# A change to a kernel

A Trainium2 kernel in raw Bass. Each change is traced through the code before it is run; then its result is given, and at the end why.

## The inputs

From the reference program:

~~~python
D_MODEL = 1024
BATCH = 1
SEQ = 256
DEPTH = 1
DEC_BATCH = 8
DEC_SEQ = 4
PAST_LEN = 2048
PAGE_SIZE = 128
D_MIX = D_MODEL
D_RET = D_MIX // 2
D_MOBA = D_MIX - D_RET
RET_HEADS = 4
RET_DK = D_RET // RET_HEADS
RET_DV = D_RET // RET_HEADS
RET_CHUNK = 128
MOBA_HEADS = 8
MOBA_HD = D_MOBA // MOBA_HEADS
MOBA_BLOCK = 256
MOBA_TOPK = 3
MOBA_Q_BLOCK = 64
N_EXPERTS = 32
TOP_K = 4
D_FF = D_MODEL
SWIGLU_LIMIT = 7.0
SWIGLU_ALPHA = 1.702
ROPE_BASE = 10000.0
EPS = 1e-5
D_IN = 4 * D_RET + 3 * D_MOBA
SPLIT_POINTS = (D_RET, 2 * D_RET, 3 * D_RET, 4 * D_RET, 4 * D_RET + D_MOBA, 4 * D_RET + 2 * D_MOBA)
NEG = -1e30
kernel_name = 'hymba_retention_moba_moe_step'
_drawn_inputs = setup_inputs
def setup_inputs(seed: int = 0) -> dict:
    key = jax.random.key(seed)
    ks = jax.random.split(key, 18)
    f32 = jnp.float32
    n_pages = PAST_LEN // PAGE_SIZE
    n_used = DEC_BATCH * n_pages
    n_phys = n_used + n_used // 4
    def nrm(k, shape, s):
        return jax.random.normal(k, shape, f32) * s
    return {
        'x_prompt': nrm(ks[0], (BATCH, SEQ, D_MODEL), 1.0),
        'x_sample': nrm(ks[1], (DEC_BATCH, DEC_SEQ, D_MODEL), 1.0),
        'cache_k': nrm(ks[2], (DEPTH, n_phys, PAGE_SIZE, MOBA_HEADS, MOBA_HD), 1.0),
        'cache_v': nrm(ks[3], (DEPTH, n_phys, PAGE_SIZE, MOBA_HEADS, MOBA_HD), 1.0),
        'state_ret': nrm(ks[4], (DEPTH, DEC_BATCH, RET_HEADS, RET_DK, RET_DV), 0.3),
        'page_table': jax.random.permutation(ks[5], n_phys)[:n_used].reshape(DEC_BATCH, n_pages).astype(jnp.int32),
        'norm1_g': 1.0 + nrm(ks[6], (DEPTH, D_MODEL), 0.02),
        'w_in': nrm(ks[7], (DEPTH, D_MODEL, D_IN), D_MODEL ** -0.5),
        'ret_norm_g': 1.0 + nrm(ks[8], (DEPTH, D_RET), 0.02),
        'w_out': nrm(ks[9], (DEPTH, D_MIX, D_MODEL), D_MIX ** -0.5),
        'norm2_g': 1.0 + nrm(ks[10], (DEPTH, D_MODEL), 0.02),
        'router_w': nrm(ks[11], (DEPTH, D_MODEL, N_EXPERTS), D_MODEL ** -0.5),
        'router_b': nrm(ks[12], (DEPTH, N_EXPERTS), 0.01),
        'w_gate_up': nrm(ks[13], (DEPTH, N_EXPERTS, D_MODEL, 2 * D_FF), D_MODEL ** -0.5),
        'b_gate_up': nrm(ks[14], (DEPTH, N_EXPERTS, 2 * D_FF), 0.01),
        'w_down': nrm(ks[15], (DEPTH, N_EXPERTS, D_FF, D_MODEL), D_FF ** -0.5),
        'b_down': nrm(ks[16], (DEPTH, N_EXPERTS, D_MODEL), 0.01),
        'final_norm_g': 1.0 + nrm(ks[17], (D_MODEL,), 0.02),
    }
def setup_inputs(seed=0):
    import zlib
    import numpy as np
    out = dict(_drawn_inputs(seed))
    spreads = {}
    factors = {'b_gate_up': 8.0, 'b_down': 8.0, 'final_norm_g': 2.853}
    for name, (base, spread) in spreads.items():
        noise = np.random.default_rng([zlib.crc32(name.encode()), seed]).standard_normal(out[name].shape)
        drawn = base * np.exp(spread * noise) if base else spread * noise
        out[name] = __import__('jax').numpy.asarray(drawn.astype(out[name].dtype))
    for name, factor in factors.items():
        out[name] = (out[name] * factor).astype(out[name].dtype)
    return out
~~~

## The kernel

This version passes the check below. Parts that the changes do not touch are left out, as marked.

~~~python
from contextlib import ExitStack
import numpy as np
import concourse.bass as bass
from concourse import mybir
F32 = mybir.dt.float32
I32 = mybir.dt.int32
U32 = mybir.dt.uint32
ALU = mybir.AluOpType
ACT = mybir.ActivationFunctionType
AXX = mybir.AxisListType.X
P = 128
D = 1024
# ... lines 13 to 17 left out
TILES = 3
TOK = LP + NS
COLS = (P, P, NS)
E = 32
# ... lines 22 to 45 left out
def shape_constants():
# ... lines 47 to 89 left out
    valid = np.ones((P, TILES))
    valid[NS:, 2] = 0.0
    put("before8", np.tile(np.tril(np.ones((8, 8)), -1).reshape(1, 64), (P, 1)))
# ... lines 93 to 95 left out
    put("earlier", np.triu(np.ones((P, P)), 1))
    put("ones", np.ones((P, P)))
# ... lines 98 to 126 left out
def build_kernel(nc, t, table, outs):
    with ExitStack() as ctx:
# ... lines 129 to 131 left out
        late_cols = sum(c for _, c in table.values()) - ncols
        WORDS = 53176
        arena = ctx.enter_context(nc.sbuf_tensor("arena", [P, WORDS], F32))
        psum = ctx.enter_context(nc.psum_tensor("psum", [P, 8, 512], F32))
# ... lines 136 to 189 left out
        Q = cur; cur += 3328
# ... lines 191 to 249 left out
        picked = at(Q + 936, TILES, E)
# ... lines 251 to 254 left out
        before = at(Q + 1114, 2, 64)
# ... lines 256 to 266 left out
        iota, earlier, ones = late_const("iota"), late_const("earlier"), late_const("ones")
# ... lines 268 to 310 left out
        wo_full, y_zero, y_ready, y_std, y_rstd, hn_ready = map(sem, (
            "wo_full", "y_zero", "y_ready", "y_std", "y_rstd", "hn_ready"))
        lg_full, d4_ready, e4_ready, gates_ready, rank_full = map(sem, (
            "lg_full", "d4_ready", "e4_ready", "gates_ready", "rank_full"))
# ... lines 315 to 343 left out
        def _(pe):
            A = Ring((0, 1), a_full, a_empty)
            V = Ring((2, 3), d_full, d_empty)
            mm, tr = nc.tensor.matmul, nc.tensor.transpose
# ... lines 348 to 360 left out
            def stay_awake(bank, times):
                for _ in range(times):
                    mm(psum[:, bank, :].rearrange("p (a b) -> p a b", a=4), ident,
                       ident.unsqueeze(1).broadcast_to([P, 4, P]), start=True, stop=True)
            pe.wait_ge(consts_in, 16)
            stay_awake(5, 2)
# ... lines 367 to 372 left out
            for tile in range(2):
                stay_awake(5, 2)
# ... lines 375 to 377 left out
            stay_awake(5, 2)
# ... lines 379 to 382 left out
            def sample_part(b):
# ... lines 384 to 386 left out
                for k in range(KC):
                    for j in range(4):
                        last = mm(psum[NS * j:NS * (j + 1), A.bank(), 0:P],
# ... lines 390 to 392 left out
            def k_unit(u):
# ... lines 394 to 401 left out
                for x in range(4):
                    for c in range(4):
                        last = mm(psum[NS * c:NS * (c + 1), bank, P * (n % 4):P * (n % 4 + 1)],
# ... lines 405 to 407 left out
            def prompt_part(b, tile):
# ... lines 409 to 414 left out
                for k in range(KC):
                    last = mm(psum[:, bank, :], h_t[:, k, tile * P:(tile + 1) * P],
# ... lines 417 to 426 left out
            stay_awake(5, 2)
# ... lines 428 to 444 left out
            for g in range(2):
                for c in range(4):
                    last = mm(psum[NS * c:NS * (c + 1), 5, NS * g:NS * (g + 1)],
# ... lines 448 to 462 left out
            def p_transposes(v):
                g, q = v // 4, v % 4
                pe.wait_ge(probs_ready, g + 1)
                n = transposes(A, [s_raw[:, g, 512 * q + 256 * x + r:512 * q + 256 * (x + 1):2]
                                   for x in range(2) for r in range(2)])
                mark[f"pt{v}"] = (a_full, n)
                return n
            def own_transposes(g):
# ... lines 471 to 474 left out
                for s in range(4):
                    last = mm(psum[NS * s:NS * (s + 1), V.bank(), P:P + 1], ident[:, s::4], sm[:, g, 50:51],
                              start=True, stop=True)
                return V.filled(last)
            def values(v, n_pt, n_own=None):
                g, q = v // 4, v % 4
                pe.wait_ge(a_empty, n_pt)
                if q == 0:
                    pe.wait_ge(s_evac, 8)
                    pe.wait_ge(d_empty, n_own)
                    pe.wait_ge(mvs_ready, 1)
                    for s in range(4):
                        mm(psum[NS * s:NS * (s + 1), 6 + g, :], pt_own[0:NS, g, s::4],
                           mv_s[0:NS, :], start=True, stop=False, skip_group_check=True)
                for x in range(2):
                    n = 2 * v + x
                    pe.wait_ge(v_in[n % 3], 64 * (n // 3 + 1))
                    for r in range(2):
                        for s in range(4):
                            j = 2 * x + r
                            last = mm(psum[NS * s:NS * (s + 1), 6 + g, :],
                                      pt_sb[:, v % 2, j * P + s:(j + 1) * P:4],
                                      v_raw(n)[:, s, 512 * r:512 * (r + 1)], start=False,
                                      stop=q == 3 and j == 3, skip_group_check=True)
                    last.then_inc(v_used, 1)
# ... lines 500 to 508 left out
            pt = p_transposes(0)
            po = own_transposes(0)
            for u in range(6):
                V.wait_empty(pe)
                heads = HEADS0[4 * u:4 * u + 4] if u < 2 else HEADS1[2 * (u - 2):2 * (u - 2) + 2]
                for n, h in enumerate(heads):
                    r = 64 * (h % 2)
                    tile, w = (0, P) if u < 2 else (1, LP)
                    last = mm(psum[:, V.bank(), n * w:(n + 1) * w],
# ... lines 518 to 520 left out
            values(0, pt, po)
            prompt_part(6, 0)
            pt = p_transposes(1)
            values(1, pt)
# ... lines 525 to 528 left out
            pt = p_transposes(2)
            values(2, pt)
# ... lines 531 to 537 left out
            for half, ring in ((0, A), (1, V)):
                ring.wait_empty(pe)
                b = ring.bank()
                for c in range(2):
                    for u in range(2):
# ... lines 543 to 545 left out
                        mm(o[:, 0:P], z[:, 2, 0, 64 * h:64 * (h + 1)], pt_prompt[:, n0, :],
                           start=True, stop=True)
                        mm(o[:, P:LP], z[:, 2, 0, 64 * h:64 * (h + 1)], pt_prompt[:, n1, :],
                           start=True, stop=False)
                        last = mm(o[:, P:LP], z[:, 2, 1, 64 * h:64 * (h + 1)],
# ... lines 551 to 564 left out
            pt = p_transposes(3)
            values(3, pt)
            evacuated(rt)
            sc = []
            for tile in range(3):
# ... lines 570 to 572 left out
                for h in range(RH):
                    last = mm(psum[0:w, V.bank(), h * w:(h + 1) * w], rk_t[:, h, lo:lo + w],
# ... lines 575 to 580 left out
            for tile, ring in ((0, A), (1, V)):
                ring.wait_empty(pe)
                for h in range(RH):
                    last = mm(psum[:, ring.bank(), h * P:(h + 1) * P], k_dec[:, tile, h, :],
# ... lines 585 to 589 left out
            pt = p_transposes(4)
            values(4, pt, po)
            o_transposes(0)
            pt = p_transposes(5)
            def output_part(tile, half, bank, chunks):
                for k in chunks:
                    last = mm(psum[:, bank, :], mix_t[:, k, tile * P:(tile + 1) * P],
# ... lines 597 to 599 left out
            def output_sample(half):
                A.wait_empty(pe)
                for k in range(KC):
                    for j in range(4):
                        last = mm(psum[NS * j:NS * (j + 1), A.bank(), 0:P], mix_t[:, k, LP:TOK],
                                  win[:, (7 + half) % 3, k, j * P:(j + 1) * P],
                                  start=k == 0, stop=k == KC - 1)
                mark[f"w_out_s{half}"] = (a_empty, A.filled(last))
            def retention_output(tile):
                A.wait_empty(pe)
                for h in range(RH):
                    o = psum[:, A.bank(), h * P:(h + 1) * P]
                    last = mm(o, sc_p[:, tile, h, :], z_rv[:, tile, h * P:(h + 1) * P],
                              start=True, stop=tile == 0, skip_group_check=True)
                    if tile == 1:
                        last = mm(o, qd_t[:, h, :], st1[:, h, :], start=False, stop=True,
                                  skip_group_check=True)
                mark["ret_out"] = (a_empty, A.filled(last))
            def sample_retention_output():
                A.wait_empty(pe)
                o = [psum[NS * h:NS * (h + 1), A.bank(), 0:P] for h in range(RH)]
                for h in range(RH):
                    mm(o[h], sc_s[0:NS, h, :], z_rv[0:NS, 2, h * P:(h + 1) * P],
                       start=True, stop=False, skip_group_check=True)
                for s in range(SEQS):
                    for h in range(RH):
                        last = mm(o[h], qdm_flat[:, h, NS * s:NS * (s + 1)], state[:, s, h, :],
                                  start=False, stop=s == SEQS - 1, skip_group_check=True)
                A.filled(last)
            pe.wait_ge(d_empty, sc[2])
            pe.wait_ge(state_in, 16)
            sample_retention_output()
            values(5, pt)
            def sample_state(h):
                pe.wait_ge(vblk_ready, h + 1)
                for half in range(2):
                    V.wait_empty(pe)
                    last = mm(psum[:, V.bank(), :], k_dec[0:NS, 2, h, :],
                              v_blk[0:NS, 4 * half:4 * half + 4, :], start=True, stop=True)
                    V.filled(last)
                mark[f"vblk{h}"] = (V.full, V.n)
            attention, retention = range(4, 8), range(4)
            pe.wait_ge(s_evac, 8)
            evacuated(prompt_mix)
            pe.wait_ge(win_in[1], 16 * 3)
            sample_state(0)
            pt = p_transposes(6)
            values(6, pt)
            sample_state(1)
            output_part(0, 0, 4, attention)
# ... lines 650 to 655 stand in the diff
            pe.wait_ge(o_norm, 1)
# ... lines 657 to 664 stand in the diff
                r = COLS[tile]
                ret_mix.append((ring, transposes(ring, [tmp[0:r, tile, c, :] for c in range(4)], r)))
            mark["ret_mix"] = [(r.full, n) for r, n in ret_mix]
            o_transposes(1)
            def logits(tile):
                w = COLS[tile]
                for k in range(KC):
                    last = mm(psum[0:w, LOGITS[tile], E * tile:E * (tile + 1)], h2_t[:, k, tile * P:tile * P + w],
                              rw[:, k, :], start=k == 0, stop=k == KC - 1)
                return last
            def norm_transposes(tile):
                for ring, k0 in ((A, 0), (V, 4)):
                    transposes(ring, [hn[:, tile, k * P:(k + 1) * P] for k in range(k0, k0 + 4)])
            evacuated(ret_mix[:1])
            output_part(0, 0, 4, retention).then_inc(wo_full, 1)
            output_part(0, 1, 6, retention).then_inc(wo_full, 1)
            pe.wait_ge(a_empty, A.n)
            pe.wait_ge(d_empty, V.n)
            output_sample(0)
            output_sample(1)
            output_part(1, 0, 5, retention).then_inc(wo_full, 1)
            output_part(1, 1, 7, attention)
            output_part(1, 1, 7, retention).then_inc(wo_full, 1)
            mark["w_out"] = (wo_full, 4)
            pe.wait_ge(hn_ready, 1)
            norm_transposes(0)
# ... lines 691 to 708 stand in the diff
                          skip_group_check=True, **flags)
            pe.wait_ge(picked_ready, 2)
            count(0, earlier, 0, start=True, stop=True)
# ... lines 712 to 720 stand in the diff
                    for bank in range(2):
                        cols = slice(512 * bank + 256 * kk + m, 512 * bank + 256 * (kk + 1), 2)
                        o = psum[:, 6 + bank, P * (2 * kk + m):P * (2 * kk + m + 1)]
                        for tile in range(2):
                            mm(o, hn[:, tile, cols], sel[:, tile].rearrange("p a b -> p (a b)"),
                               start=tile == 0, stop=False, skip_group_check=True)
                    for bank in range(2):
                        cols = slice(512 * bank + 256 * kk + m, 512 * bank + 256 * (kk + 1), 2)
                        o = psum[:, 6 + bank, P * (2 * kk + m):P * (2 * kk + m + 1)]
                        rows = slice(NS * bank, NS * (bank + 1))
                        last = mm(o, hn[rows, 2, cols], sel[rows, 2].rearrange("p a b -> p (a b)"),
                                  start=False, stop=True, skip_group_check=True)
                if kk == 1:
                    last.then_inc(xt_full, 1)
            def combine(m, units):
                for u in units:
                    tile, half = u // 2, u % 2
                    if u >= 2:
                        pe.wait_ge(comb_added, m * 5 + (u - 1))
                    if u < 4:
                        last = mm(psum[:, 3 + half, :], sgt[:, P * tile:P * (tile + 1)],
                                  out2[:, 512 * half:512 * (half + 1)], start=True, stop=True)
                    else:
                        for j in range(4):
                            last = mm(psum[NS * j:NS * (j + 1), 3, 0:256], sgt[:, 2 * P:2 * P + NS],
                                      out2[:, 256 * j:256 * (j + 1)], start=True, stop=True)
                    last.then_inc(comb_full, 1)
            def bias(n, e):
                pe.wait_ge(u_read, n * 2 + (e + 1))
                for b, g in ((0, 0), (1, 1), (0, 1), (1, 0)):
                    mm(psum[64 * g:64 * (g + 1), b, :], esel[E * b:E * (b + 1), e, :],
                       bgu[E * b:E * (b + 1), g, :], start=True, stop=False, skip_group_check=True)
            def turn_a(n, e):
                pe.wait_ge(a_ready, n * 2 + (e + 1))
                for m in range(4):
                    last = tr(psum[:, 5, P * m:P * (m + 1)], a_sb[:, m::4], ident)
                last.then_inc(at_full, 1)
            def place_y(m, halves):
                pe.wait_ge(sgt_ready, m + 1)
                pe.wait_ge(comb_added, m * 5)
                for tile, half in halves:
                    mm(psum[:, TAIL_BANKS[tile][half], :], ident, y[:, tile, 512 * half:512 * (half + 1)],
                       start=True, stop=False, skip_group_check=True)
                mm(psum[:, 0, 0:256], ident, y_quarters, start=True, stop=False, skip_group_check=True)
            def combine_last(m):
# ... lines 766 to 769 left out
                def token_tile(tile, half):
                    return mm(psum[:, TAIL_BANKS[tile][half], :], sgt[:, P * tile:P * (tile + 1)],
                              out2[:, 512 * half:512 * (half + 1)], start=False, stop=True,
                              skip_group_check=True)
                for j in range(4):
                    last = mm(psum[NS * j:NS * (j + 1), 0, 0:256], sgt[:, 2 * P:2 * P + NS],
# ... lines 776 to 780 left out
                mm(psum[:, 5, 0:1], same_row, stat[:, 52:53],
# ... lines 782 to 785 left out
            def pair(n, landed, ahead):
# ... lines 787 to 789 left out
                for e in range(2):
                    lhs = slice(SLOTS * e, SLOTS * (e + 1))
                    for kk in range(4):
                        slot, value = landed(PARTS * e + kk)
                        pe.wait_ge(wt_in[slot], value)
                        for m in range(2):
                            for b in range(2):
                                for g in range(2):
                                    c = 1024 * g + 512 * b
                                    last = mm(psum[64 * g:64 * (g + 1), b, :], xt[:, 2 * kk + m, lhs],
# ... lines 800 to 824 left out
                    for q in range(2):
                        slot, value = landed(PARTS * e + 4 + q)
                        pe.wait_ge(wt_in[slot], value)
                        for m in range(4):
                            for g in range(2):
                                last = mm(psum[64 * g:64 * (g + 1), 2, :],
# ... lines 831 to 834 left out
            def last_pair(n, landed):
                pe.wait_ge(xt_ready, n + 1)
                pe.wait_ge(esel_ready, n + 1)
                def gates(e):
                    lhs = slice(SLOTS * e, SLOTS * (e + 1))
                    for kk in range(4):
                        slot, value = landed(4 * e + kk)
                        pe.wait_ge(wt_in[slot], value)
                        for m in range(2):
                            for b in range(2):
                                for g in range(2):
                                    c = 1024 * g + 512 * b
                                    last = mm(psum[64 * g:64 * (g + 1), 6 * e + b, :], xt[:, 2 * kk + m, lhs],
                                              gate_slot[slot][:, m, c:c + 512], start=False,
                                              stop=kk == 3 and m == 1, skip_group_check=True)
                        last.then_inc(w_used, 1)
                def down(e, q):
                    slot, value = landed(8 + 2 * e + q)
                    if e == 1 and q == 1:
                        pe.wait_ge(half_in, 16)
                    else:
                        pe.wait_ge(wt_in[slot], value)
                    a_t = at_last if e else at_sb
                    for m in range(4):
                        if e == 1 and q == 1 and m == 2:
                            pe.wait_ge(wt_in[slot], value)
                        for g in range(2):
                            last = mm(psum[64 * g:64 * (g + 1), 1 if e else 2, :],
                                      a_t[:, m, SLOTS * q:SLOTS * (q + 1)],
                                      down_slot[slot][:, m, 512 * g:512 * (g + 1)],
                                      start=q == 0 and m == 0, stop=q == 1 and m == 3)
                    last.then_inc(w_used, 1)
                bias(n, 0)
                gates(0)
                pe.wait_ge(sgt_ready, n + 1)
                pe.wait_ge(out_ready, n * 2 + 1)
                combine(n, range(2))
                for b, g in ((0, 0), (1, 1), (0, 1), (1, 0)):
                    mm(psum[64 * g:64 * (g + 1), 6 + b, :], esel[E * b:E * (b + 1), 1, :],
                       bgu[E * b:E * (b + 1), g, :], start=True, stop=False, skip_group_check=True)
                turn_a(n, 0)
                combine(n, range(2, 5))
                pe.wait_ge(selg_ready, n + 1)
                pe.wait_ge(u_read, n * 2 + 2)
                for tile in range(3):
                    last = tr(psum[:, 0, P * tile:P * (tile + 1)],
                              selg[:, tile].rearrange("p a b -> p (a b)"), ident)
                last.then_inc(sgt_full, 1)
                gates(1)
                pe.wait_ge(at_ready, n * 2 + 1)
                down(0, 0)
                turn_a(n, 1)
                down(0, 1)
                place_y(n + 1, ((0, 0),))
                pe.wait_ge(at_ready, n * 2 + 2)
                down(1, 0)
                down(1, 1)
            stay_awake(V.bank(), 1)
# ... lines 893 to 901 stand in the diff
            last.then_inc(gt_full, 1)
            stay_awake(4, 2)
            pe.wait_ge(bias_in, 48)
            pe.sem_inc(out_ready, 1)
            pe.sem_inc(sgt_full, 1)
            def in_turn(i, half):
                return lambda part: ((12 * half + part) % RING, i * 48 + 16 * ((12 * half + part) // RING + 1))
            def in_extra(n):
                return lambda part: (part % RING, n * 32 + (16 * (part // RING) - 112)) if part % RING < 4 else \
                    (part, n * 16 + 144)
            with pe.Fori(0, PAIRS // 2 - 1) as i:
                pair(i * 2, in_turn(i, 0), True)
                pair(i * 2 + 1, in_turn(i, 1), True)
            pair(PAIRS - 2, in_turn(PAIRS // 2 - 1, 0), True)
            last_pair(PAIRS - 1, in_turn(PAIRS // 2 - 1, 1))
            more = extra_pairs(pe)
            with pe.If(more > 0):
                pe.wait_ge(out_half, 1)
                pe.wait_ge(y_placed, 3)
                with pe.Fori(PAIRS, more + PAIRS) as n:
                    pe.wait_ge(xt_ready, n)
                    pe.wait_ge(sgt_ready, n + 1)
                    gather(n, 0)
                    gather(n, 1)
                    pair(n, in_extra(n), False)
                place_y(more + PAIRS, ((0, 0), (0, 1), (1, 0), (1, 1)))
            with pe.Else():
                pe.nop()
            combine_last(more + PAIRS)
        @block.scalar
        def _(act):
            A = Ring((0, 1), a_full, a_empty)
            chain = [0]
            def link(ins):
                chain[0] += 1
                ins.then_inc(act_step, 1)
                act.wait_ge(act_step, chain[0])
            def copy(out, in_, scale=1.0):
                return nc.scalar.activation(out, in_, ACT.Copy, scale=scale)
            def evacuate(out, rows=P, width=512):
                A.wait_full(act)
                A.emptied(copy(out, psum[0:rows, A.bank(), 0:width]))
            def evacuate_sample(out):
                A.wait_full(act)
# ... lines 946 to 999 left out
            def evacuate_pt(v):
                if v >= 2:
                    act.wait_ge(v_used, 2 * (v - 1))
                evacuate(pt_sb[:, v % 2, :])
# ... lines 1004 to 1036 left out
            evacuate_scores(5)
            evacuate_sample(z[0:NS, 0, 2, :])
            act.wait_ge(mk_stored, 32)
            evacuate_block(z[:, 1])
            evacuate_scores(6)
            evacuate_block(z[:, 1], 1)
            evacuate_scores(7)
            evacuate_sample(z[0:NS, 1, 2, :])
            evacuate_block(z_rv)
            probabilities(0)
            evacuate_block(z_rv, 1)
            evacuate_sample(z_rv[0:NS, 2, :])
            evacuate_pt(0)
            act.wait_ge(p_bias, 1)
            for b in range(MH):
                ins = nc.scalar.activation(s_prompt[:, b, :], s_prompt[:, b, :], ACT.Exp,
                                           bias=pm[:, 16 + b:17 + b], scale=SCALE,
                                           accum_out=pm[:, 32 + b:33 + b])
            for h in range(MH):
                s = s_prompt[:, 8 + 2 * h:10 + 2 * h, :]
                ins = nc.scalar.activation(s, s, ACT.Exp, bias=pm[:, 24 + h:25 + h], scale=SCALE,
                                           accum_out=pm[:, 40 + h:41 + h])
            ins.then_inc(p_exp, 1)
            evacuate_block(z_rg)
            evacuate_pt(1)
            evacuate_block(z_rg, 1)
            evacuate_sample(z_rg[0:NS, 2, :])
            evacuate_pt(2)
            probabilities(1)
            for u in range(0, 6, 2):
                evacuate(pt_prompt[:, 4 * u:4 * u + 4, :].rearrange("p b t -> p (b t)"))
            A.wait_full(act)
            A.emptied(copy(mix_t[:, 4:6, 0:LP], psum[:, A.bank(), :].rearrange("p (c w) -> p c w", c=2)))
            evacuate_t(rq_t, 0)
            evacuate_t(rq_t, 2)
            evacuate_t(rk_t, 0)
            evacuate(qd_t.rearrange("p h t -> p (h t)"))
            evacuate_pt(3)
            evacuate(st1.rearrange("p h t -> p (h t)"))
            evacuate_pt(4)
            evacuate_pt(5)
            act.wait_ge(qdec_ready, 1)
            act.wait_ge(kdec_ready, 1)
            evacuate_sample(ret_o[0:NS, 2].rearrange("p h d -> p (h d)"))
# ... lines 1081 to 1093 stand in the diff
                act.wait_ge(y_ready, n + 1)
                link(nc.scalar.activation(hn[:, tile, :], y[:, tile, :], ACT.Square,
                                          accum_out=stat[:, 9 + tile:10 + tile]))
                nc.scalar.activation(stat[:, 12 + tile:13 + tile], stat[:, 9 + tile:10 + tile], ACT.Sqrt,
                                     scale=1.0 / D, bias=const("eps")).then_inc(y_std, 1)
            def scaled(n, tile):
                act.wait_ge(y_rstd, n + 1)
                copy(hn[:, tile, :], y[:, tile, :], scale=stat[:, 15 + tile:16 + tile])\
                    .then_inc(hn_ready, 1)
            root(0, 0)
            evacuate_sample(out_s0[0:NS, :])
            evacuate_sample(out_s1[0:NS, :])
            scaled(0, 0)
            root(1, 2)
            scaled(1, 2)
            act.wait_ge(st2_stored, 16)
            root(2, 1)
            evacuate_scaled(h2_t, P, 0, range(4), gain[:, 8:16])
            evacuate_scaled(h2_t, NS, 2, range(KC), gain[:, 8:16])
            evacuate_scaled(h2_t, P, 1, range(4), gain[:, 8:16])
            act.wait_ge(hn_ready, 2)
            copy(hn[NS:2 * NS, 2, :], hn[0:NS, 2, :]).then_inc(hn_copied, 1)
            act.wait_ge(d4_ready, 1)
            nc.scalar.activation(top_w, top_w, ACT.Exp).then_inc(e4_ready, 1)
            def gathered(n):
                act.wait_ge(xt_full, n + 1)
                for k in range(KC):
                    ins = copy(xt[:, k, :], psum[:, 6 + k // 4, P * (k % 4):P * (k % 4 + 1)],
                               scale=gain[:, 20 + 4 * (k % 2) + k // 2:21 + 4 * (k % 2) + k // 2])
                ins.then_inc(xt_ready, 1)
            def pair(n, ahead):
                for e in range(2):
                    act.wait_ge(glu_ready, n * 2 + (e + 1))
                    nc.scalar.activation(sg_sb, g_sb, ACT.Sigmoid, scale=ALPHA).then_inc(sigm_ready, 1)
                    act.wait_ge(at_full, n * 2 + (e + 1))
                    copy(at_sb.rearrange("p q t -> p (q t)"), psum[:, 5, :]).then_inc(at_ready, 1)
                    if e == 0:
                        act.wait_ge(sgt_full, n + 2)
                        copy(sgt, psum[:, 7, 0:TILES * P]).then_inc(sgt_ready, 1)
                    elif ahead:
                        gathered(n + 1)
                    act.wait_ge(w_used, n * 12 + PARTS * (e + 1))
                    for g in range(2):
                        ins = copy(out2[64 * e:64 * (e + 1), 512 * g:512 * (g + 1)],
# ... lines 1138 to 1179 left out
        def _(dve):
# ... lines 1181 to 1447 left out
            v.tensor_scalar(hn[:, 1, :], y[:, 1, :], stat[:, 16:17], None, ALU.mult).then_inc(hn_ready, 1)
# ... lines 1449 to 1460 left out
                v.tensor_tensor(dst, dst, w, ALU.mult).then_inc(selg_ready, 1)
            dve.wait_ge(moe_zero, 1)
            dve.wait_ge(router_in, 32)
            dve.wait_ge(late_in, 16)
            for tile in (0, 2, 1):
                w = COLS[tile]
                dve.wait_ge(lg_full, 2 if tile == 1 else 1)
                link(v.tensor_tensor(lg[0:w, tile, :], psum[0:w, LOGITS[tile], E * tile:E * (tile + 1)], rb[0:w, :],
                                     ALU.add))
                link(v.max(top_v[:, tile, :], lg[:, tile, :]))
                link(v.max_index(top_i[:, tile, :], top_v[:, tile, :], lg[:, tile, :]))
                link(v.tensor_copy(top_f[:, tile, :], top_i[:, tile, 0:4]))
                link(v.tensor_tensor(hot[:, tile], iota[:, 0:E].unsqueeze(1).broadcast_to([P, 4, E]),
                                     top_f[:, tile, :].unsqueeze(2).broadcast_to([P, 4, E]), ALU.is_equal))
                ins = v.reduce_sum(picked[:, tile, :], hot[:, tile].rearrange("p k e -> p e k"), axis=AXX)
                if tile == 2:
                    link(ins)
                    ins = v.tensor_scalar(picked[:, tile, :], picked[:, tile, :],
                                          const("valid")[:, 2:3], None, ALU.mult)
                ins.then_inc(picked_ready, 1)
            v.tensor_tensor(top_w, top_v[:, :, 0:4], top_v[:, :, 0:1].broadcast_to([P, TILES, 4]),
                            ALU.subtract).then_inc(d4_ready, 1)
            dve.wait_ge(picked_ready, 3)
            link(v.tensor_scalar(picked_off, picked, -BIG, BIG, ALU.mult, ALU.add))
            dve.wait_ge(moe_zero, 2)
            dve.wait_ge(rank_full, 1)
            v.tensor_tensor(rankm[:, :, 0:E], psum[:, 5, 0:3 * E].rearrange("p (t e) -> p t e", t=3),
                            picked_off, ALU.add).then_inc(rank_ready, 1)
            slots0 = iota[:, 0:SLOTS]
            dve.wait_ge(rank_ready, 1)
            v.tensor_copy(rankm[NS:2 * NS, 2, 0:E], rankm[0:NS, 2, 0:E]).then_inc(rank_ready, 1)
            dve.wait_ge(rank_ready, 2)
            one_hot(0, slots0, 0, False)
            hot12 = hot.rearrange("p t k e -> p (t k) e")
            hotw12 = hotw.rearrange("p t k e -> p (t k) e")
            valid = const("valid").unsqueeze(2).broadcast_to([P, TILES, E])
            dve.wait_ge(e4_ready, 1)
            link(v.reduce_sum(stat[:, 56:59], top_w, axis=AXX))
            link(v.reciprocal(stat[:, 59:62], stat[:, 56:59]))
            link(v.tensor_tensor(top_w, top_w, stat[:, 59:62].unsqueeze(2).broadcast_to([P, TILES, 4]), ALU.mult))
            link(v.tensor_tensor(hotw12, hot12,
                                 top_w.rearrange("p t k -> p (t k)").unsqueeze(2).broadcast_to([P, 12, E]),
                                 ALU.mult))
# ... lines 1504 to 1510 stand in the diff
                                 iota[:, SLOTS::SLOTS].unsqueeze(2).broadcast_to([P, 4, PAIRS]), ALU.is_gt))
            link(v.reduce_sum(n_over_f, flat, axis=AXX))
            v.tensor_copy(n_over_i, n_over_f).then_inc(over_ready, 1)
            def choose_bias(first):
                v.tensor_copy(esel[0:2 * E], late_const("expert")[0:2 * E, bass.ds(first, 2)].unsqueeze(2)
                              .broadcast_to([2 * E, 2, SLOTS]))\
                    .then_inc(esel_ready, 1)
            def pair(n, ahead, gates_of_both_first=False):
                for e in range(2):
                    m = n * 2 + e
                    dve.wait_ge(w_used, n * 12 + ((4 if gates_of_both_first else PARTS) * e + 4))
                    first_bank = 6 * e if gates_of_both_first else 0
                    u = psum[:, first_bank:first_bank + 2, :].rearrange("p b (f two) -> p b f two", two=2)
                    two = lambda w: w.rearrange("p (b f) -> p b f", b=2)
                    v.tensor_scalar(two(g_sb), u[:, :, :, 0], LIMIT, None, ALU.min).then_inc(glu_ready, 1)
                    v.tensor_scalar(two(l_sb), u[:, :, :, 1], LIMIT, -LIMIT, ALU.min, ALU.max)\
                        .then_inc(u_read, 1)
                    dve.wait_ge(glu_ready, m + 1)
                    dve.wait_ge(u_read, m + 2)
                    v.scalar_tensor_tensor(l_sb, l_sb, 1.0, g_sb, ALU.add, ALU.mult)\
                        .then_inc(lin_ready, 1)
                    dve.wait_ge(lin_ready, m + 1)
                    dve.wait_ge(sigm_ready, m + 1)
                    v.tensor_tensor(a_sb, l_sb, sg_sb, ALU.mult).then_inc(a_ready, 1)
                    if e == 0:
                        added(n)
                    elif ahead:
                        choose_bias(n * 2 + 2)
            def added(n):
                for i in range(5):
                    tile, half = i // 2, i % 2
                    dve.wait_ge(comb_full, n * 5 + (i + 1))
                    if i < 4:
                        dst, got = y[:, tile, 512 * half:512 * (half + 1)], psum[:, 3 + half, :]
                    else:
                        dst, got = y_quarters, psum[:, 3, 0:256]
                    v.tensor_tensor(dst, got, dst, ALU.add).then_inc(comb_added, 1)
            def place_y():
                for tile, half in ((0, 1), (1, 0), (1, 1)):
                    v.tensor_copy(psum[:, TAIL_BANKS[tile][half], :], y[:, tile, 512 * half:512 * (half + 1)])\
                        .then_inc(y_placed, 1)
            dve.wait_ge(y_ready, 2)
            for j in range(4):
# ... lines 1554 to 1628 left out
        def _(pool):
# ... lines 1630 to 1635 left out
            link(g_.memset(stat, 0.0))
            pool.sem_inc(zeroed, 1)
            link(g_.memset(z[:, :, 2, :], 0.0))
            pool.sem_inc(zeroed, 1)
            g_.memset(qk.rearrange("p a b c -> p (a b c)"), 0.0).then_inc(qk_zero, 1)
            g_.memset(q_own.rearrange("p a b c -> p (a b c)"), 0.0).then_inc(qk_zero, 1)
            pool.wait_ge(k_rows_ready, 1)
            for u in range(K_UNITS):
                if u >= 4:
                    pool.wait_ge(k_trans, u - 3)
                pool.indirect_dma_start(out=k_raw[:, u % 4, :], out_offset=None, in_=ck,
                                        in_offset=bass.IndirectOffsetOnAxis(ap=k_rows[:, u:u + 1], axis=0),
                                        bounds_check=n_phys * 32 - 1).then_inc(k_in[u % 4], 16)
            def v_set(n):
                if n < 2:
                    pool.wait_ge(k_trans, K_UNITS - 2 + 2 * n)
                elif n > 2:
                    pool.wait_ge(v_used, n - 2)
                if n == 8:
                    pool.wait_ge(*mark["block6"])
                for s in range(4):
                    row = v_rows[:, 4 * (n // 8) + s, n % 8:n % 8 + 1]
                    pool.indirect_dma_start(out=v_raw(n)[:, s, :], out_offset=None, in_=cv,
                                            in_offset=bass.IndirectOffsetOnAxis(ap=row, axis=0),
                                            bounds_check=n_phys * 64 - 1).then_inc(v_in[n % 3], 16)
            def v_block(h):
                if h:
                    pool.wait_ge(*mark[f"vblk{h - 1}"])
                g_.tensor_tensor(v_blk[0:NS],
                                 z_rv[0:NS, 2, h * P:(h + 1) * P].unsqueeze(1).broadcast_to([NS, SEQS, P]),
                                 const("seq_mask")[0:NS].unsqueeze(2).broadcast_to([NS, SEQS, P]),
                                 ALU.mult).then_inc(vblk_ready, 1)
            pool.wait_ge(v_rows_ready, 1)
            for n in range(8):
                v_set(n)
            pool.wait_ge(*mark["block6"])
            link(g_.memset(qdm_flat.rearrange("p a b -> p (a b)"), 0.0))
            pool.sem_inc(qdm_zero, 1)
            for n in range(8, 12):
                v_set(n)
            pool.wait_ge(tables_in, 16)
            pool.wait_ge(*mark["pt3"])
            wait_all(pool, mark["z5"])
            pool.wait_ge(*mark["sc"])
# ... lines 1680 to 1687 stand in the diff
            pool.wait_ge(st2_ready, 1)
            pool.dma_start(outs[4][0, 0].rearrange("h k v -> k h v"), st2).then_inc(st2_stored, 16)
            pool.wait_ge(state_new, 1)
            pool.dma_start(outs[7][0].rearrange("s h k v -> k (s h) v"),
                           state.rearrange("p s h v -> p (s h) v")).then_inc(state_stored, 16)
            pool.wait_ge(*mark["pt7"])
            link(g_.memset(y[:, 2, :], 0.0))
            pool.sem_inc(y_zero, 1)
            wait_all(pool, mark["ret_mix"])
            link(g_.memset(lg.rearrange("p a b -> p (a b)"), 0.0))
            link(g_.memset(out2, 0.0))
            pool.sem_inc(moe_zero, 1)
            pool.wait_ge(*mark["w_out"])
            g_.memset(sgt, 0.0)
            g_.memset(rankm.rearrange("p a b -> p (a b)"), BIG)
            link(g_.memset(gates.rearrange("p a b -> p (a b)"), 0.0))
            pool.sem_inc(moe_zero, 1)
        @block.sync
        def _(sp):
            head = table["lane"][0] + 2
            sp.dma_start(consts[:, 0:head], t["shape_consts"][:, 0:head]).then_inc(consts_in, 16)
            sp.dma_start(x_sb[0:NS, 2, :], x_s).then_inc(x_in[2], 16)
            sp.dma_start(x_sb[:, 0, :], x_p[:, 0, :]).then_inc(x_in[0], 16)
            sp.dma_start(gain_in[0:8, :], t["norm1_g"][0].rearrange("(k p) -> k p", p=P)).then_inc(gains_in, 16)
            sp.dma_start(gain_in[8:16, :], t["norm2_g"][0].rearrange("(k p) -> k p", p=P)).then_inc(gains_in, 16)
            sp.dma_start(gain_in[16:20, :], t["ret_norm_g"][0].rearrange("(k p) -> k p", p=P)).then_inc(gains_in, 16)
            sp.dma_start(gain2_in[0:4, :], t["norm2_g"][0].rearrange("(k c) -> k c", k=4)).then_inc(gains_in, 16)
            sp.dma_start(page_all, t["page_table"].rearrange("s n -> (s n)").partition_broadcast(P)).then_inc(pages_in, 16)
            sp.dma_start(x_sb[:, 1, :], x_p[:, 1, :]).then_inc(x_in[1], 16)
            def load_block(b):
                if b >= 3:
                    sp.wait_ge(*mark[f"block{b - 3}"])
                src = w_in[:, :, 512 * BLOCKS[b]:512 * (BLOCKS[b] + 1)] if b < 7 else \
                    w_out[:, :, 512 * (b - 7):512 * (b - 6)]
                sp.dma_start(win[:, b % 3], src).then_inc(win_in[b % 3], 16)
            def store(prompt, sampled, slot, done):
                sp.dma_start(prompt[0, 0].rearrange("(t p) h d -> p t (h d)", p=P),
                             z[:, slot, 0:2, :]).then_inc(done, 16)
                sp.dma_start(sampled[0].rearrange("s i h d -> (s i) (h d)"),
                             z[0:NS, slot, 2, :]).then_inc(done, 16)
            load_block(0)
            load_block(1)
            sp.dma_start(consts[:, head:], t["shape_consts"][:, head:ncols]).then_inc(tables_in, 16)
# ... lines 1731 to 1844 left out
~~~

## The check

Each version is built for the chip and then run in the instruction-level simulator with its race detector on. The run must end, and the outputs must be finite and agree with the reference within bounds. A version can fail by a data race, a semaphore race, a deadlock, NaN or inf, wrong values, a read of memory that it has not written, or a refusal by the build. The simulator fills memory that was never written with NaN and refuses most reads of bytes that still belong to an earlier tile.

## Change 1, to the kernel above

~~~diff
--- before.py
+++ after.py
@@ -650,6 +650,8 @@
             pe.wait_ge(a_empty, n_st1)
             retention_output(0)
             retention_output(1)
+            pt = p_transposes(7)
+            values(7, pt)
             pe.wait_ge(own_ready, 1)
             output_part(1, 0, 5, attention)
             sample_state(2)
@@ -657,8 +659,6 @@
             pe.wait_ge(win_in[2], 16 * 3)
             output_part(0, 1, 6, attention)
             sample_state(3)
-            pt = p_transposes(7)
-            values(7, pt)
             pe.wait_ge(ret_ready, 1)
             ret_mix = []
             for tile, ring in ((0, A), (1, V), (2, A)):
@@ -691,18 +691,19 @@
             n_0 = (A.n, V.n)
             pe.wait_ge(hn_ready, 2)
             n_2 = transposes(A, [hn[0:NS, 2, k * P:(k + 1) * P] for k in range(KC)], NS)
+            stay_awake(4, 2)
+            pe.wait_ge(hn_ready, 3)
+            norm_transposes(1)
             pe.wait_ge(a_empty, n_0[0])
             pe.wait_ge(d_empty, n_0[1])
             pe.wait_ge(router_in, 32)
             logits(0)
-            pe.wait_ge(hn_ready, 3)
-            norm_transposes(1)
             pe.wait_ge(a_empty, n_2)
             logits(2).then_inc(lg_full, 1)
-            stay_awake(7, 1)
             pe.wait_ge(a_empty, A.n)
             pe.wait_ge(d_empty, V.n)
             logits(1).then_inc(lg_full, 1)
+            stay_awake(7, 1)
             pe.wait_ge(late_in, 16)
             def count(tile, lhs, src, **flags):
                 return mm(psum[:, 5, E * tile:E * (tile + 1)], lhs, picked[:, src, :],
@@ -712,9 +713,13 @@
             count(1, ones, 0, start=False, stop=False)
             count(2, ones, 0, start=False, stop=False)
             count(2, earlier, 2, start=False, stop=False)
+            stay_awake(7, 1)
             pe.wait_ge(picked_ready, 3)
             count(1, earlier, 1, start=False, stop=True)
             count(2, ones, 1, start=False, stop=True).then_inc(rank_full, 1)
+            for tile in range(TILES):
+                last = mm(psum[:, 0, 0:E], ones, picked[:, tile, :], start=tile == 0, stop=tile == TILES - 1)
+            last.then_inc(rank_full, 1)
             def gather(n, kk):
                 pe.wait_ge(sel_ready, n + 1)
                 for m in range(2):
@@ -893,9 +898,6 @@
             pe.wait_ge(hn_copied, 1)
             gather(0, 0)
             gather(0, 1)
-            for tile in range(TILES):
-                last = count(3, ones, tile, start=tile == 0, stop=tile == TILES - 1)
-            last.then_inc(rank_full, 1)
             pe.wait_ge(gates_ready, 1)
             for tile in range(3):
                 last = tr(psum[0:E, 2, P * tile:P * (tile + 1)], gates[:, tile, 0:E], ident)
@@ -1081,13 +1083,13 @@
             evacuate_pt(6)
             evacuate(ret_o[:, 0].rearrange("p h d -> p (h d)"))
             evacuate(ret_o[:, 1].rearrange("p h d -> p (h d)"))
+            evacuate_pt(7)
             wait_all(act, mark["z6"])
             nc.scalar.activation(sig_g, z_rg.rearrange("p t (h d) -> p t h d", h=RH),
                                  ACT.Sigmoid).then_inc(sig_ready, 1)
             act.wait_ge(var_ready, 1)
             nc.scalar.activation(stat[:, 36:48], stat[:, 24:36], ACT.Sqrt, scale=1.0 / P,
                                  bias=const("eps")).then_inc(std_ready, 1)
-            evacuate_pt(7)
             evacuate_scaled(mix_t, P, 0, range(4), gain[:, 16:20])
             evacuate_scaled(mix_t, NS, 2, range(4), gain[:, 16:20])
             def root(n, tile):
@@ -1504,7 +1506,7 @@
             link(v.reduce_sum(gates[:, :, 0:E], hotw.rearrange("p t k e -> p t e k"), axis=AXX))
             v.tensor_tensor(gates[:, :, 0:E], gates[:, :, 0:E], valid, ALU.mult).then_inc(gates_ready, 1)
             dve.wait_ge(rank_full, 2)
-            tot = psum[:, 5, 3 * E:4 * E].rearrange("p (n e) -> p n e", e=2)
+            tot = psum[:, 0, 0:E].rearrange("p (n e) -> p n e", e=2)
             link(v.reduce_max(pair_n, tot, axis=AXX))
             flat = flag.rearrange("p r n -> p (r n)")
             link(v.tensor_tensor(flag, pair_n.unsqueeze(1).broadcast_to([P, 4, PAIRS]),
@@ -1680,8 +1682,8 @@
             v_block(0)
             v_set(12)
             v_set(13)
+            v_set(14)
             v_block(1)
-            v_set(14)
             v_set(15)
             v_block(2)
             v_block(3)
~~~

### Trace

1. The diff, hunk by hunk.
 - PE: `p_transposes(7)`/`values(7)` move ahead of `own_ready`, output parts and `sample_state(2)`, `(3)`. They touch ring A, `pt_sb[:, 1]`, bank 7, `v_in`, `v_used`.
 - PE: `stay_awake(4, 2)` is added, `norm_transposes(1)` goes before `logits(0)`, and `stay_awake(7, 1)` goes after `logits(1)`.
 - PE: another `stay_awake(7, 1)` is added after the partial counts. The totals now go to bank 0, columns 0:32, with the second `rank_full` increment; the old `count(3, ...)` in bank 5 is removed.
 - ACT: `evacuate_pt(7)` moves before `sig_g` and the square root.
 - DVE: `tot` reads bank 0.
 - Pool: `v_set(14)` moves before `v_block(1)`.

2. Does ring A still match? PE fills pt6, retention 0, retention 1, pt7, then `ret_mix`. ACT empties `evacuate_pt(6)`, `ret_o[:, 0]`, `ret_o[:, 1]`, `evacuate_pt(7)`, then `mix_t`. `sample_state` uses V and `output_part` fixed banks, so the pt7 ordinal is unchanged, and `mark["pt7"]` with it.

3. Can the earlier `values(7)` hang? It needs sets 14 and 15.
 - `v_set(12)` waits `v_used` 10, `v_set(13)` 11, `v_set(14)` 12; the last comes from `values(5)`, ahead of `sample_state(0)` on PE.
 - `v_block(1)` waits `vblk0`, from `sample_state(0)`. `sample_state(1)` then finds `vblk_ready` 2.
 - `v_set(15)` waits 13, from the first half of `values(6)`.
 - `v_block(2)` and `v_block(3)` follow set 15 and are not needed by `values(7)`. No cycle.

4. Are slots reused safely? Set 14 goes to slot 2, last used by set 11, the twelfth `v_used`. Set 15 goes to slot 0, last used by set 12, the thirteenth. PE waits 64*5=320 on `v_in[2]` and 64*6=384 on `v_in[0]`, full counts. `evacuate_pt(7)` waits `v_used` 12, so `pt_sb[:, 1]` is no longer read by `values(5)`.

5. Could ACT's delayed sigmoid close a cycle? `evacuate_pt(7)` needs only pt7, issued right after `retention_output(1)`, which ACT already needed for `ret_o[:, 1]`. pt7's own waits are `probs_ready` 2 and a ring slot. Neither depends on `sig_ready` or `std_ready`.

6. Does anything rely on pt7 being late? Pool's memset of `y[:, 2, :]` waits it, but first waits `state_new` and the state stores. Other users are left out. `values(7)` alone writes bank 7 here; `output_part(1, 1, 7, ...)` stays after `o_transposes(1)`.

7. Is bank 4 free at `stay_awake(4, 2)`? Its last content is tile 0 half 0 of the output, read to make `y[:, 0]`. `hn_ready` 1 follows `y_ready` and ACT's `scaled(0, 0)`, and PE has waited 2. The logits are issued afterwards.

8. Does `norm_transposes(1)` before `logits(0)` block? The A fills are tile 0, tile 2, tile 1; the third needs only tile 0 emptied, which ACT does first. V has two banks for tiles 0 and 1. `hn_ready` 3 comes from `v.tensor_scalar(hn[:, 1, :]...)`, ahead of DVE's logits loop. `lg_full` still rises after logits 0 and 2, then after 1.

9. Could `stay_awake(7, 1)` destroy logits? The tuple `LOGITS` is left out. The passing order wrote bank 7 after logits 0 and 2, so those are not in 7. Whether `LOGITS[1]` is 7 the printed lines do not show. Output data in bank 7 has been consumed before `hn_ready` 3.

10. Is bank 0 free for the totals? PE has waited `a_empty` for `A.n`, so ACT has finished both A banks. `picked_ready` 3 covers all three tiles, with tile 2's invalid rows zeroed. First matmul `start=True`, third `stop=True`; [128, 32] fits one bank.

11. Who overwrites bank 0 next? `bias(0, 0)`. Gathers use 6 and 7, the gates transpose 2, `stay_awake` `V.bank()` (2 or 3) and 4. `bias` reads `esel`, whose producer `choose_bias` comes after `link(v.reduce_max(pair_n, tot, axis=AXX))` on DVE, and that link waits for completion. `last_pair` prints the `esel_ready` wait; `pair`'s opening is left out, but its bias needs the same data. The read is therefore ordered first.

12. `rank_full`: matmuls complete in program order as the Trainium skill's TensorE page states, so 1 means the ranks and 2 the totals. DVE reads bank 5 while PE writes bank 0: different banks, no collision. The totals keep the same 32 values, viewed as 16 by 2.

13. Weighing: no printed line shows a failure. The riskiest new access is the totals in bank 0, closed by the linked `reduce_max` before `choose_bias`; the residual doubt is the unseen `LOGITS[1]`. The forecast is a pass.

Verdict before the run: it passes the check (chance of passing: 77 in 100).

### Result

The version passed the check. It also gave the right result on a Trainium2 chip.

## Why change 1 passed

A near version failed with a data race:

~~~text
PsumBankConflict: PSUM bank conflict (core 0): DVE READ(psum) and the earlier PE WRITE(psum) both use PSUM bank 7, partitions 0-31, and nothing orders them: the earlier instruction is PE instruction #1401 and engine DVE is only synchronized with PE instructions through #1383.
Prior Instruction I-1691 :  PE Matmult out=[dt.float32@psum_set+3584:[[4096, 128], [1, 512]]] in=[dt.float32@arena_set+32768:[[53176, 128], [0, 4], [1, 128]], dt.float32@arena_set+32768:[[53176, 128], [1, 128]]] start_tensor_calc=True stop_tensor_calc=True tile_size=(128, 128) tile_position=(0, 0) 
[cut]
~~~

From that version to this one:

~~~diff
--- before.py
+++ after.py
@@ -692,5 +692,5 @@
             pe.wait_ge(hn_ready, 2)
             n_2 = transposes(A, [hn[0:NS, 2, k * P:(k + 1) * P] for k in range(KC)], NS)
-            stay_awake(7, 2)
+            stay_awake(4, 2)
             pe.wait_ge(hn_ready, 3)
             norm_transposes(1)
~~~

The easiest place to break is the new `stay_awake(4, 2)`, a PE write issued after `pe.wait_ge(hn_ready, 2)` and before `pe.wait_ge(hn_ready, 3)`. Bank 4 held `output_part(0, 0, 4, ...)`. The printed ACT calls run `root(0, 0)`, `scaled(0, 0)`, `root(1, 2)`, `scaled(1, 2)`, so `hn_ready` 1 already implies `y_ready` for tile 0, and its bank has been read.

Bank 7 holds `output_part(1, 1, 7, ...)`, half of tile 1. Its scaled result is the third `hn_ready`, from `v.tensor_scalar(hn[:, 1, :], ...)`. The near version wrote `stay_awake(7, 2)` before that wait. The message reports a DVE read and PE #1401 in bank 7, with DVE synchronized only through #1383. Eight transposes for tile 0, eight for tile 2 and two keep-awake matmuls are 18 instructions, exactly 1401 minus 1383. So #1383 is likely the last output matmul, and the read is likely the tile 1 residual addition; the message does not name it.

The rule, from the PSUM page and the message, is that two engines using one bank and quadrant must be ordered. The earlier kernel's `stay_awake(7, 1)` was protected by standing after `pe.wait_ge(hn_ready, 3)`. The new totals in bank 0 are ordered by `pe.wait_ge(a_empty, A.n)` before them and the linked `reduce_max` before `choose_bias`.

The trace in hindsight. The forecast was right. Step 7 decided it: bank 4 is tile 0's bank, and PE had waited `hn_ready` 2. Step 9 also placed the release of bank 7 before `hn_ready` 3, a wait that the near version's two bank 7 writes came ahead of.

Step 6 is false in "waits `state_new` and the state stores": Pool waits `st2_ready` and `state_new` and issues both stores, but no printed Pool line waits `st2_stored` or `state_stored` before the memset of `y[:, 2, :]`.

Step 5 is false in "needs only pt7": `evacuate_pt(7)` also waits `v_used` 12, as step 4 says. That count comes from `values(5)`, ahead of pt7 on PE, so no cycle follows.

Steps 6, 7 and 9 rest partly on left-out lines or on `LOGITS`. The pass settles for this schedule that `stay_awake(7, 1)` after `logits(1)` raises no conflict, without giving the value of `LOGITS[1]`.

To carry over. When a keep-awake matmul is moved or added, find the last reader of its PSUM bank and check that a wait already passed on PE covers that read, since a wait for other tiles whose increments come before that read does not.
